# A change to a kernel

A Trainium2 kernel in raw Bass for eight cores. Each change is traced through the code before it is run; then its result is given, and at the end why.

## The inputs

From the reference program:

~~~python
D_MODEL = 1024
BATCH = 8
SEQ = 2048
DEPTH = 1
DEC_BATCH = 128
DEC_SEQ = 8
PAST_LEN = 16384
MIX_WIDTH = D_MODEL
RET_WIDTH = MIX_WIDTH // 2
RET_HEADS = 4
RET_HD = RET_WIDTH // RET_HEADS
CONV_WIDTH = MIX_WIDTH - RET_WIDTH
CONV_K = 3
RET_CHUNK = 128
ROPE_BASE = 10000.0
D_FF = ((8 * D_MODEL + 3 * 256 - 1) // (3 * 256)) * 256
IN_COLS = 4 * RET_WIDTH + 3 * CONV_WIDTH
NORM_EPS = 1e-6
GN_EPS = 1e-5
def setup_inputs(seed: int = 0) -> dict:
    key = jax.random.key(seed)
    ks = jax.random.split(key, 16)
    f32 = jnp.float32
    nrm = lambda k, s, sc: jax.random.normal(k, s, f32) * sc
    return {
        "x_prompt": nrm(ks[0], (BATCH, SEQ, D_MODEL), 1.0),
        "x_sample": nrm(ks[1], (DEC_BATCH, DEC_SEQ, D_MODEL), 1.0),
        "state_conv": nrm(ks[2], (DEPTH, DEC_BATCH, CONV_K - 1, CONV_WIDTH), 1.0),
        "state_ret": nrm(ks[3], (DEPTH, DEC_BATCH, RET_HEADS, RET_HD, RET_HD), 0.5),
        "norm1_g": 1.0 + nrm(ks[4], (DEPTH, D_MODEL), 0.01),
        "w_in": nrm(ks[5], (DEPTH, D_MODEL, IN_COLS), D_MODEL ** -0.5),
        "conv_w": nrm(ks[6], (DEPTH, CONV_K, CONV_WIDTH), 0.5),
        "ret_gn_g": 1.0 + nrm(ks[7], (DEPTH, RET_WIDTH), 0.01),
        "w_out": nrm(ks[8], (DEPTH, MIX_WIDTH, D_MODEL), MIX_WIDTH ** -0.5),
        "norm2_g": 1.0 + nrm(ks[9], (DEPTH, D_MODEL), 0.01),
        "w_gate": nrm(ks[10], (DEPTH, D_MODEL, D_FF), D_MODEL ** -0.5),
        "w_up": nrm(ks[11], (DEPTH, D_MODEL, D_FF), D_MODEL ** -0.5),
        "w_down": nrm(ks[12], (DEPTH, D_FF, D_MODEL), D_FF ** -0.5),
        "norm_f_g": 1.0 + nrm(ks[13], (D_MODEL,), 0.01),
    }
~~~

## The kernel

This version passes the check below. Parts that the changes do not touch are left out, as marked.

~~~python
import numpy as np
from contextlib import ExitStack
import concourse.bass as bass
import concourse.mybir as mybir
from concourse.bass_utils import run_bass_kernel_spmd
F32 = mybir.dt.float32
BF16 = mybir.dt.bfloat16
AF = mybir.ActivationFunctionType
ALU = mybir.AluOpType
D = 1024
SEQ = 2048
NCORES = 8
DEC_PER = 16
DEC_SEQ = 8
PAST_LEN = 16384
H = 4
HD = 128
CW = 512
DFF = 2816
NFC = 22
INC = 3584
NT = 17
SMP = 16
EPS = 1e-6
GN_EPS = 1e-5
NGU = 11
HB = DEC_PER // 2
HALF_POS = SEQ // 2
SOON = 4
LATER = 10
GUQ = 704
MIX = [[0, 1, 2, 3], [4, 5, 6, 7], [8, 9, 10, 11], [12, 13, 14, 15], [SMP]]
FFN = [[0, 1, 2, 3], [4, 5, 6, 7], [8, 9, 10], [11, 12, 13], [14, 15, SMP]]
BQ, BK, BV, BG, BB, BC, BX = range(7)
CONV_BLK = (BC, BX, BB)
LOAD_ORDER = (BQ, BK, BV, BG, BC, BX, BB)
FIRST = ("K0 X0*2 Y0 K0 X0 P0 Y0 X0 K0 P0 Y0 X4 P0 Y0 K0*6 P0 Y4 Q0*3 P4 Q0 Q4 Q0*4 Q4 R0.00 Q0 X1 Q0 R0.01 Q0 Y1 Q0 R0.02 Q4 P1 "
         "G0 R0.10 G0 Z4 G0 X1 R0.03 G0 Y1 R0.11 G4 R0.04 P1 C0 R0.12 C0*2 X1 C0 R0.20 C4 Y1 R0.13 "
         "R0.21 C0*2 R0.22 P1 C0 R0.14 C0 R0.30 X1 C0*2 R0.31 R0.23 C0 Y1 C0 R0.32 C4 R0.24 C4 P1 R0.33 ")
MIDDLE = ("Qn Xm {0} Qn {1} Ym Qn {0} Gn Pm Gn Rn.00 Gn*2 Rn.01 J4 Qn Xm Qn Rn.02 Ym Qn S4 Bo W0 Bo Pm J4 Rn.03 Bo No Rn.10 Bo "
          "Rn.04 Mo Qn No Rn.11 Qn Mo Ho Qn Rn.12 Xm S4 Bo Ho W0 Bo Ym Bo Rn.13 Rn.20 No Bo J4 Pm Mo Qn Rn.14 No Qn Rn.21 Mo W0 "
          "Qn Ho Cn Rn.22 Xm Cn Ho S4 Cn Rn.30 Ym Cn Rn.23 Cn J4 Rn.31 Cn Rn.24 W0 Cn Rn.32 Cn Pm Cn Rn.33 Cn S4 Cn Rn.34 Cn ")
LAST = ("Q3*3 S4 G3*2 R3.00 G3 S4 G3 R3.01 Q3 S4 Q3 R3.02 Q3 B2 V4 B2 R3.03 B2 N2 R3.10 B2 R3.04 M2 Q3 N2 R3.11 Q3 M2 "
        "H2 Q3 R3.12 B2 L0 H2 B2*2 R3.13 R3.20 N2 B2 M2 Q3 R3.14 N2 Q3 R3.21 M2 Q3 H2 C3 R3.22 C3 L0*3 H2 C3 R3.30 B4*2 "
        "C3 R3.23 C3 R3.31 N4 C3 R3.24 C3 R3.32 M4 C3*2 R3.33 H4 C3*2 R3.34 C3 ")
DRAIN = ("F0*4 L0*5 B3*2 F0*2 V3 N3 B3*2 F0 M3 F0 N3 H3 B3*2 M3 F0*2 N3 H3 B3*2 L0*2 W0*2 M3 F0*2 H3 N3 F0*2 M3 F0*2 H3 "
# ... lines 47 to 60 left out
        name, _, times = word.partition("*")
# ... lines 62 to 64 left out
        for _ in range(int(times or 1)):
# ... lines 66 to 69 left out
WORK = _work()
def qstep(g, k):
    if g == 4:
        return k, 0
    return (k // 4, k % 4) if g == 0 else (k % 3, k // 3)
def cstep(g, k):
    if g == 4:
        return None, k
    if g == 0:
        return (k, 0) if k < 4 else ((k - 4) // 2, 1 + k % 2)
    return k // 3, k % 3
def dstep(b, k):
    return (k % 4, k // 4) if b == 0 else (k // 2, k % 2)
def _count():
    bank, tp, so, oo, xo, no, ro, eo = {}, {}, {}, {}, {}, {}, {}, {}
    def b(key):
        bank[key] = len(bank)
    for st, g, k in WORK:
        T = MIX[g] if st not in "FDEU" else FFN[g]
# ... lines 89 to 137 left out
            s, half = dstep(g, k)
            b(("d", T[s], half))
        elif st == "E":
            eo[T[k]] = len(eo)
    return bank, tp, so, oo, xo, no, ro, eo
BANK, TP, SO, OO, XO, NO, RO, EO = _count()
BY_ON = sorted(OO, key=OO.get)
BY_X = sorted(XO, key=XO.get)
BY_N = sorted(NO, key=NO.get)
BY_ROT = sorted(RO, key=RO.get)
def _const_tables():
    half = HD // 2
    inv = (np.float32(10000.0) ** (-(np.arange(half, dtype=np.float32)) / np.float32(half))).astype(np.float32)
    gam = 1.0 - 2.0 ** (-5.0 - np.arange(H, dtype=np.float64))
    tabs = np.zeros((NT, 2, 128, 512), np.float32)
    p = np.arange(128)
    for t in range(NT):
        if t != SMP:
            pos = (128 * t + p).astype(np.float32)
            power = 128.0 * t + p + 1.0 - HALF_POS
        else:
            pos = (PAST_LEN + (p % DEC_SEQ)).astype(np.float32)
            power = (p % DEC_SEQ) + 1.0 - DEC_SEQ
        ang = (pos[:, None] * inv[None, :]).astype(np.float32).astype(np.float64)
        for i, scale in enumerate((gam[None, :] ** power[:, None], gam[None, :] ** (-power[:, None]) * (HD ** -0.5))):
            tabs[t, i, :, 0:256] = (np.cos(ang)[:, None, :] * scale[:, :, None]).reshape(128, 256)
            tabs[t, i, :, 256:512] = (np.sin(ang)[:, None, :] * scale[:, :, None]).reshape(128, 256)
    j = p[:, None]
    i = p[None, :]
    mask_p = (j <= i).astype(np.float32)
    mask_s = ((j <= i) & (j // DEC_SEQ == i // DEC_SEQ)).astype(np.float32)
    m1 = (p[:, None] // DEC_SEQ == np.arange(DEC_PER)[None, :]).astype(np.float32)
    return tabs, mask_p, mask_s, m1, gam ** float(SEQ - HALF_POS), gam ** float(DEC_SEQ)
def build_program():
    _, _, _, _, g_end, g_smp = _const_tables()
    nc = bass.Bass("TRN2", target_bir_lowering=False)
    def din(name, shape, dt=F32):
        return nc.dram_tensor(name, list(shape), dt, kind="ExternalInput").ap()
    def dout(name, shape, dt=F32):
        return nc.dram_tensor(name, list(shape), dt, kind="ExternalOutput").ap()
    def dtmp(name, shape, dt):
        return nc.dram_tensor(name, list(shape), dt, kind="Internal").ap()
    x_d = din("x", [NT * 128, D])
    sc_d = din("sconv", [2 * DEC_PER, CW])
    sr_d = din("sret", [DEC_PER, H, HD, HD])
    w_in_d = din("w_in", [D, INC])
    w_out_d = din("w_out", [D, D])
    w_gate_d = din("w_gate", [D, DFF])
    w_up_d = din("w_up", [D, DFF])
    w_down_d = din("w_down", [DFF, D])
    g1b_d = din("g1b", [128, D])
    g2b_d = din("g2b", [128, D])
    gfb_d = din("gfb", [128, D])
    gngT_d = din("gngT", [128, 4])
    cwT_d = din("cwT", [128, 4, 3])
    tabs_d = din("tabs", [NT, 2, 128, 512])
    maskp_d = din("mask_p", [128, 128])
    masks_d = din("mask_s", [128, 128])
    m1_d = din("m1", [128, DEC_PER])
    ident_d = din("ident", [128, 128])
    y_d = dout("y", [NT * 128, D])
    convp_d = dout("convp", [2, CW])
    retp_d = dout("retp", [H, HD, HD])
    convs_d = dout("convs", [2 * DEC_PER, CW])
    rets_d = dout("rets", [DEC_PER, H, HD, HD])
    gate_s = dtmp("gate_s", [D, DFF], BF16)
    up_s = dtmp("up_s", [D, DFF], BF16)
    x2_s = dtmp("x2_s", [NT, 128, D], F32)
    h2_s = dtmp("h2_s", [NT, 128, D], BF16)
    with ExitStack() as st:
        def sb(stack, name, shape, dt=F32):
            return stack.enter_context(nc.sbuf_tensor(name, [128] + list(shape), dt))
        def sem(name):
            return st.enter_context(nc.semaphore(name))
# ... lines 212 to 222 left out
        bnag = sb(st, "bnag", [H, 2])
        gvar = sb(st, "gvar", [H])
# ... lines 225 to 229 left out
        with ExitStack() as mix:
# ... lines 231 to 237 left out
            Rf = [sb(mix, "Rf%d" % i, [HB, HD]) for i in range(2)]
            Vblk = sb(mix, "Vblk", [HB, HD], BF16)
            qf = sb(mix, "qf", [H, 128])
            xTs = sb(mix, "xTs", [H, 128])
            h1s = sb(mix, "h1s", [8, 128], BF16)
            oTs = sb(mix, "oTs", [8, 128], BF16)
            sgTs = sb(mix, "sgTs", [4, 128], BF16)
            Ccps = sb(mix, "Ccps", [4, 128])
            us = sb(mix, "us", [4 * DEC_PER, 2 + DEC_SEQ])
            STs = sb(mix, "STs", [H, 128], BF16)
            h1T.append(sb(mix, "h1T1", [8, 512], BF16))
            tab = [sb(mix, "tab%d" % i, [512]) for i in range(4)]
            ra = [sb(mix, "ra%d" % i, [512]) for i in range(2)]
            rm = [sb(mix, "rm%d" % i, [512]) for i in range(2)]
            Ccp = [sb(mix, "Ccp%d" % i, [512]) for i in range(4)]
            u = sb(mix, "u", [2 + 512])
            oT = sb(mix, "oT", [8, 512], BF16)
            qk_tok = sb(mix, "qk_tok", [5, 2, 512], BF16)
            v_tok = sb(mix, "v_tok", [5, 512], BF16)
            sgT = sb(mix, "sgT", [4, 512], BF16)
            qkT = sb(mix, "qkT", [8, 128], BF16)
            ST = sb(mix, "ST", [H, 128], BF16)
            on = sb(mix, "on", [512], BF16)
# ... lines 261 to 264 left out
            maskp = sb(mix, "maskp", [128])
# ... lines 266 to 280 left out
        banks = [st.enter_context(nc.psum_tensor("pb%d" % i, [128, 512], F32)) for i in range(4)]
        pS = st.enter_context(nc.psum_tensor("pS", [128, 4, 128], F32))
        pO = st.enter_context(nc.psum_tensor("pO", [128, 4, 128], F32))
        pI = st.enter_context(nc.psum_tensor("pI", [128, 4, 128], F32))
        pT = st.enter_context(nc.psum_tensor("pT", [128, 8, 128], BF16))
        id_in, g1_in, g2_in, gf_in, const_in = sem("id_in"), sem("g1_in"), sem("g2_in"), sem("gf_in"), sem("const_in")
        w_in_in = [sem("w_in_in%d" % i) for i in range(7)]
        w_out_in = sem("w_out_in")
        gate_cast = [sem("gate_cast%d" % i) for i in range(4)]
        up_cast = [sem("up_cast%d" % i) for i in range(4)]
        gu_in = [sem("gu_in%d" % j) for j in range(NGU)]
        wdn_in = [sem("wdn_in%d" % i) for i in range(2)]
        xin_in = [sem("xin_in%d" % i) for i in range(2)]
        x_first = [sem("x_first%d" % i) for i in range(3)]
        xr_in = [sem("xr_in%d" % i) for i in range(2)]
        xb_in = [sem("xb_in%d" % i) for i in range(4)]
        tab_in = [sem("tab_in%d" % i) for i in range(4)]
        rf_in = [sem("rf_in%d" % i) for i in range(2)]
        h2T_in, sc_in = sem("h2T_in"), sem("sc_in")
        x2_out = [sem("x2_out%d" % i) for i in range(2)]
        rf_out = [sem("rf_out%d" % i) for i in range(2)]
        y_out = [sem("y_out%d" % i) for i in range(4)]
        h2_out, cvp_out, cvs_out, rp_out = sem("h2_out"), sem("cvp_out"), sem("cvs_out"), sem("rp_out")
        bank_full = [sem("bank_full%d" % i) for i in range(4)]
        pt_full, s_full, o_full, i_full = sem("pt_full"), sem("s_full"), sem("o_full"), sem("i_full")
        bank_free = [sem("bank_free%d" % i) for i in range(4)]
        pt_free, s_free, o_free = sem("pt_free"), sem("s_free"), sem("o_free")
        sq_done = [sem("sqx_done"), sem("sqh_done"), sem("sqy_done")]
# ... lines 309 to 313 left out
        block = st.enter_context(nc.Block())
        def filled(e, key):
            n = BANK[key]
            e.wait_ge(bank_full[n % 4], n // 4 + 1)
            return banks[n % 4]
        def drained(e, key):
            n = BANK[key]
            e.wait_ge(bank_free[n % 4], n // 4 + 1)
        def free_sem(key):
            return bank_free[BANK[key] % 4]
        def turned(e, key):
            e.wait_ge(pt_full, TP[key] + 1)
        def turned_out(e, key):
            e.wait_ge(pt_free, TP[key] + 1)
        def h1(g):
            return h1s if g == 4 else h1T[g % 2]
        def slot(t):
            return 4 if t == SMP else t % 4
        def cols(t):
            return slice(0, 128) if t == SMP else slice(128 * (t % 4), 128 * (t % 4) + 128)
        def before(seq, t):
            i = seq.index(t)
            return seq[i - 1] if i else None
        def x_buf(i):
            if 2 <= i < 5:
                return (xr[0][:, :], xr[1][:, :], Rf[0][:, :, :].rearrange("p b v -> p (b v)"))[i - 2], x_first[i - 2], 16
            n = i if i < 2 else i - 3
            return xin[n % 2][:, :], xin_in[n % 2], 16 * (n // 2 + 1)
        def last_conv(g):
            return ("c", 4, None, 2) if g == 4 else ("c", g, 3, 2)
        def tensor_program(pe):
            def bank_for(key):
                n = BANK[key]
                if n >= 4:
                    pe.wait_ge(bank_free[n % 4], n // 4)
                return banks[n % 4], bank_full[n % 4]
            def dense(key, chunks, N):
                bk, done = bank_for(key)
                for i, (lhsT, rhs) in enumerate(chunks):
                    ins = pe.matmul(bk[:, 0:N], lhsT=lhsT, rhs=rhs, start=(i == 0), stop=(i == len(chunks) - 1))
                ins.then_inc(done, 1)
            def dense4(key, w):
                bk, done = bank_for(key)
                for c in range(4):
                    for kc in range(8):
                        ins = pe.matmul(bk[:, c * 128:(c + 1) * 128], lhsT=w[:, kc, c * 128:(c + 1) * 128],
                                        rhs=h1s[:, kc, :], start=(kc == 0), stop=(kc == 7))
                ins.then_inc(done, 1)
            def turn(key, count, src):
                n = TP[key]
                if n:
                    pe.wait_ge(pt_free, n)
                for a in range(count):
                    ins = pe.transpose(out=pT[:, a, :], in_=src(a), identity=identb[:, :])
                ins.then_inc(pt_full, 1)
            pe.wait_ge(identb_done, 1)
            for stage, g, k in WORK:
                T = MIX[g] if stage not in "FD" else FFN[g]
                N = 128 * len(T)
# ... lines 373 to 412 left out
                elif stage == "R":
                    s, r = divmod(k, 5)
                    t = T[s]
                    if r == 0:
                        pe.wait_ge(qk_done, max(RO[t, BQ], RO[t, BK]) + 1)
                        turn(("qk", t), 8, lambda a: qk_tok[:, slot(t), a // 4, (a % 4) * 128:(a % 4 + 1) * 128])
                    elif r == 1:
# ... lines 420 to 446 left out
                elif stage == "S":
                    if k == 0:
                        pe.wait_ge(qk_done, RO[SMP, BK] + 1)
                        turn(("qk", SMP), 8, lambda a: qk_tok[:, 4, a // 4, (a % 4) * 128:(a % 4 + 1) * 128])
                    elif k == 1:
# ... lines 452 to 512 left out
        def scalar_program(act):
            prior = []
            def square(kind, n, col, src):
                if prior:
                    act.wait_ge(*prior.pop())
                prior.append((sq_done[kind], n + 1))
                c = kind * NT + col
                act.activation(out=junk[:, :], in_=src, func=AF.Square, scale=1.0 / 32.0,
                               accum_out=ss[:, c:c + 1]).then_inc(sq_done[kind], 1)
            act.wait_ge(pool_own, 1)
            act.activation(out=junk[:, 0:4], in_=mhalf[:, :], func=AF.Silu).then_inc(warm, 1)
            prior.append((warm, 1))
            def normed(t):
                act.wait_ge(gn_done, OO[t] + 1)
                prior_tile = before(BY_ON, t)
                if prior_tile is not None:
                    turned(act, ("on", prior_tile))
                for h in range(4):
                    ins = act.activation(out=on[:, h * 128:(h + 1) * 128], in_=pO[:, h, :], func=AF.Identity,
                                         scale=grstd[:, h:h + 1], bias=gnmr[:, h:h + 1])
                ins.then_inc(o_free, 1)
            for stage, g, k in WORK:
                T = MIX[g] if stage not in "FDEU" else FFN[g]
                N = 128 * len(T)
# ... lines 537 to 541 left out
                elif stage == "P":
                    t = T[k]
                    turned(act, ("x", t))
                    act.activation(out=h1(g)[:, :, cols(t)], in_=pT[:, :, :], func=AF.Copy).then_inc(pt_free, 1)
                elif stage == "Q":
                    blk, s = qstep(g, k)
                    t = T[s]
                    if blk == BV:
                        bk = filled(act, ("q", t, BV))
                        if 4 <= t < SMP:
                            act.wait_ge(i_full, t - 3)
                        act.activation(out=v_tok[:, slot(t), :], in_=bk[:, :], func=AF.Copy).then_inc(free_sem(("q", t, BV)), 1)
                elif stage == "G":
                    bk = filled(act, ("g", g, k))
                    if g == 4:
                        act.activation(out=sgTs[:, :, :], in_=bk[:, :], func=AF.Silu).then_inc(free_sem(("g", 4, 0)), 1)
                    else:
                        if k == 0 and g:
                            turned_out(act, ("on", MIX[g - 1][-1]))
                        act.activation(out=sgT[:, k, :], in_=bk[:, :], func=AF.Silu).then_inc(free_sem(("g", g, k)), 1)
                elif stage == "C":
                    cc, i = cstep(g, k)
                    if i == 0:
# ... lines 565 to 567 left out
                        dst = Ccps[:, :, :] if g == 4 else Ccp[cc][:, :]
                        act.activation(out=dst, in_=bk[:, :], func=AF.Copy).then_inc(free_sem(("c", g, cc, 0)), 1)
                elif stage == "R":
                    s, r = divmod(k, 5)
                    t = T[s]
                    if r == 0:
                        turned(act, ("qk", t))
                        act.activation(out=qkT[:, :, :], in_=pT[:, :, :], func=AF.Copy).then_inc(pt_free, 1)
                    elif r == 2:
                        act.wait_ge(i_full, t + 1)
                        if t < 15:
                            act.activation(out=Rbf[:, :, :], in_=pI[:, :, :], func=AF.Copy).then_inc(rbf_done, 1)
                        else:
                            for h in range(4):
# ... lines 582 to 585 left out
                elif stage == "S":
                    if k == 0:
                        turned(act, ("qk", SMP))
                        act.activation(out=qkT[:, :, :], in_=pT[:, :, :], func=AF.Copy)
                        act.activation(out=qf[:, :, :], in_=pT[:, 0:4, :], func=AF.Copy).then_inc(pt_free, 1)
                    elif 2 <= k < 10:
                        it = k - 2
                        h, c0 = it // 2, (it % 2) * 64
                        bk = filled(act, ("xt", it))
                        act.activation(out=xTs[:, h, c0:c0 + 64], in_=bk[:, 0:64], func=AF.Copy,
                                       scale=float(g_smp[h])).then_inc(free_sem(("xt", it)), 1)
                    elif k == 11:
                        normed(SMP)
# ... lines 599 to 606 left out
                elif stage == "H":
                    t = T[k]
                    turned(act, ("h", t))
                    if NO[t]:
                        act.wait_ge(h2_out, 16 * NO[t])
                    act.activation(out=h2st[:, :, :], in_=pT[:, :, :], func=AF.Copy).then_inc(pt_free, 1)
                    turned_out(act, ("h", t))
                    act.dma_start(out=h2_s[t], in_=h2st[:, :, :].rearrange("p kc n -> p (kc n)")).then_inc(h2_out, 16)
                elif stage == "F" and k % 2 == 0:
# ... lines 616 to 619 left out
                    elif g:
                        drained(act, ("f", g - 1, NFC - 2 + fc, 1))
                    act.activation(out=sgg[fc % 2][:, 0:N], in_=bk[:, 0:N], func=AF.Silu).then_inc(free_sem(("f", g, fc, 0)), 1)
                elif stage == "E":
                    t = T[k]
# ... lines 625 to 627 left out
        def vector_program(dve):
            owned = [0]
            def mark(ins):
                owned[0] += 1
                ins.then_inc(own, 1)
            def settle():
                dve.wait_ge(own, owned[0])
            def spread(t):
# ... lines 636 to 647 left out
                dve.wait_ge(ag_done, n + 1)
            def gated(t, dst, gate):
                turned(dve, ("on", t))
                for h in range(4):
                    ins = dve.scalar_tensor_tensor(out=dst[:, h, cols(t)], in0=pT[:, h, :], scalar=gngT[:, h:h + 1],
                                                   in1=gate[:, h, cols(t)], op0=ALU.mult, op1=ALU.mult)
                ins.then_inc(pt_free, 1)
            def taps(out, src, cc, L):
                mark(dve.tensor_scalar(out=out, in0=src(2), scalar1=cwT[:, cc, 2:3], scalar2=None, op0=ALU.mult))
                for j in (1, 0):
                    settle()
                    mark(dve.scalar_tensor_tensor(out=out, in0=src(j), scalar=cwT[:, cc, j:j + 1], in1=out,
                                                  op0=ALU.mult, op1=ALU.add))
# ... lines 661 to 663 left out
            for stage, g, k in WORK:
                T = MIX[g] if stage not in "FDEU" else FFN[g]
                N = 128 * len(T)
# ... lines 667 to 674 left out
                elif stage == "Z":
                    bk = filled(dve, "z")
                    dve.wait_ge(const_in, 80)
                    dve.tensor_copy(out=us[:, :, 0:2], in_=bk[:, 0:128].rearrange("p (b j) -> p b j", j=2)
                                    ).then_inc(free_sem("z"), 1)
                    drained(dve, "z")
                elif stage == "Q":
                    blk, s = qstep(g, k)
                    t = T[s]
                    if blk != BV:
                        i = RO[t, blk]
                        bk = filled(dve, ("q", t, blk))
                        dve.wait_ge(tab_in[i % 4], 16 * (i // 4 + 1))
                        if i >= 2:
                            dve.wait_ge(qk_done, i - 1)
                        cos = tab[i % 4][:, 0:256].rearrange("p (h d) -> p h d", h=4).unsqueeze(2).to_broadcast([128, 4, 2, 64])
                        sin = tab[i % 4][:, 256:512].rearrange("p (h d) -> p h d", h=4).unsqueeze(2).to_broadcast([128, 4, 2, 64])
                        ps4 = bk[:, :].rearrange("p (h t d) -> p h t d", h=4, t=2)
                        dve.tensor_tensor(out=ra[i % 2][:, :].rearrange("p (h t d) -> p h t d", h=4, t=2), in0=ps4, in1=cos,
                                          op=ALU.mult)
                        dve.tensor_tensor(out=rm[i % 2][:, :].rearrange("p (h t d) -> p h t d", h=4, t=2),
                                          in0=ps4[:, :, ::-1, :], in1=sin, op=ALU.mult).then_inc(free_sem(("q", t, blk)), 1)
                elif stage == "C" and g == 4:
                    cc, i = cstep(g, k)
                    u3 = us[:, :, :].rearrange("p (c b) l -> p c b l", c=4)
                    if i == 1:
                        drained(dve, ("c", 4, None, 0))
                        bk = filled(dve, ("c", 4, None, 1))
                        dve.tensor_tensor(out=us[:, :, 2:10], in0=bk[:, :].rearrange("p (b l) -> p b l", l=DEC_SEQ),
                                          in1=Ccps[:, :, :].rearrange("p c (b l) -> p (c b) l", l=DEC_SEQ),
                                          op=ALU.mult).then_inc(free_sem(("c", 4, None, 1)), 1)
                        drained(dve, ("c", 4, None, 1))
                        for c in range(4):
                            taps(Ccps[:, c, :].rearrange("p (b l) -> p b l", l=DEC_SEQ),
                                 lambda j: u3[:, c, :, j:j + DEC_SEQ], c, DEC_SEQ)
                        dve.tensor_copy(out=convT[:, :, :].rearrange("p c (b j) -> p (c b) j", j=2),
                                        in_=us[:, :, DEC_SEQ:DEC_SEQ + 2]).then_inc(convT_done, 1)
                    elif i == 2:
                        bk = filled(dve, ("c", 4, None, 2))
                        settle()
                        dve.tensor_tensor(out=oTs[:, 4:8, :], in0=bk[:, :].rearrange("p (c n) -> p c n", c=4),
                                          in1=Ccps[:, :, :], op=ALU.mult).then_inc(free_sem(("c", 4, None, 2)), 1)
                elif stage == "C":
                    cc, i = cstep(g, k)
# ... lines 719 to 724 left out
                    elif i == 1:
# ... lines 726 to 730 left out
                        dve.tensor_tensor(out=u[:, 2:514], in0=bk[:, :], in1=Ccp[cc][:, :],
                                          op=ALU.mult).then_inc(free_sem(("c", g, cc, 1)), 1)
                        drained(dve, ("c", g, cc, 1))
                        settle()
# ... lines 735 to 745 left out
                    else:
                        bk = filled(dve, ("c", g, cc, 2))
                        settle()
                        dve.tensor_tensor(out=oT[:, 4 + cc, :], in0=bk[:, :], in1=Ccp[cc][:, :],
                                          op=ALU.mult).then_inc(free_sem(("c", g, cc, 2)), 1)
                elif stage == "V":
                    nr = 32 if g == 4 else 2
                    bk = filled(dve, ("v", g))
                    dst = convs_o if g == 4 else convp_o
                    dve.tensor_copy(out=dst[0:nr, :, :], in_=bk[0:nr, :].rearrange("p (c n) -> p c n", c=4)).then_inc(free_sem(("v", g)), 1)
                elif stage == "R":
                    s, r = divmod(k, 5)
                    t = T[s]
                    if r == 1:
                        dve.wait_ge(s_full, SO[t] + 1)
                        dve.tensor_tensor(out=ST[:, :, :], in0=pS[:, :, :],
                                          in1=maskp[:, :].unsqueeze(1).to_broadcast([128, 4, 128]),
                                          op=ALU.mult).then_inc(s_free, 1)
                    elif r == 2:
                        spread(t)
                    elif r == 4:
                        drained(dve, ("g", g, 3))
                        gated(t, oT, sgT)
                elif stage == "S":
# ... lines 770 to 774 left out
                    elif 2 <= k < 10:
                        it = k - 2
                        for q4 in range(2):
                            bk = filled(dve, ("st", it, q4))
                            part = Rf[it % 2][:, 4 * q4:4 * q4 + 4, :]
                            dve.scalar_tensor_tensor(out=part, in0=part, scalar=float(g_smp[it // 2]),
                                                     in1=bk[:, :].rearrange("p (b v) -> p b v", b=4),
                                                     op0=ALU.mult, op1=ALU.add).then_inc(free_sem(("st", it, q4)), 1)
                    elif k == 10:
                        spread(SMP)
# ... lines 785 to 787 left out
                elif stage == "B":
# ... lines 789 to 793 left out
                    part = xr[n % 2][:, half * 512:(half + 1) * 512]
                    dve.tensor_tensor(out=part, in0=bk[:, :], in1=part, op=ALU.add).then_inc(free_sem(("o", t, half)), 1)
                elif stage == "M":
                    t = T[k]
# ... lines 798 to 804 left out
                elif stage == "F" and k % 2:
# ... lines 806 to 808 left out
                    dve.tensor_tensor(out=aT[:, fc, 0:N], in0=bk[:, 0:N], in1=sgg[fc % 2][:, 0:N],
                                      op=ALU.mult).then_inc(free_sem(("f", g, fc, 1)), 1)
                elif stage == "D":
                    s, half = dstep(g, k)
                    bk = filled(dve, ("d", T[s], half))
                    dve.wait_ge(xb_in[s], 16 * sum(s < len(FFN[b]) for b in range(g + 1)))
                    part = xr[s][:, half * 512:(half + 1) * 512]
                    dve.tensor_tensor(out=part, in0=bk[:, :], in1=part, op=ALU.add).then_inc(free_sem(("d", T[s], half)), 1)
                elif stage == "U":
                    t = T[k]
# ... lines 819 to 823 left out
        def gpsimd_program(pool):
            owned = [0]
            def mark(ins):
                owned[0] += 1
                ins.then_inc(pool_own, 1)
            def settle():
                pool.wait_ge(pool_own, owned[0])
            def load_w_in(blk):
                pool.dma_start(out=w_in[blk][:, :, :], in_=w_in_d[:, blk * 512:(blk + 1) * 512].rearrange("(kc p) n -> p kc n", p=128)
                               ).then_inc(w_in_in[blk], 16)
            def power(kind, n, t):
                c = kind * NT + t
                pool.wait_ge(sq_done[kind], n + 1)
                mark(pool.tensor_scalar(out=ms[:, c:c + 1], in0=ss[:, c:c + 1], scalar1=EPS, scalar2=None, op0=ALU.add))
                settle()
                pool.tensor_tensor(out=rstd[:, c:c + 1], in0=ms[:, c:c + 1], in1=mhalf[:, 0:1],
                                   op=ALU.pow).then_inc(rs_done[kind], 1)
            def head_norm(t):
                n = OO[t]
                pool.wait_ge(ag_done, n + 1)
                if n:
                    pool.wait_ge(o_free, n)
                pool.tensor_scalar(out=gvar[:, :], in0=bnag[:, :, 1], scalar1=GN_EPS, scalar2=None, op0=ALU.add)
                mark(pool.tensor_scalar(out=gnmr[:, :], in0=bnag[:, :, 0], scalar1=-1.0, scalar2=None, op0=ALU.mult))
                settle()
                mark(pool.tensor_tensor(out=grstd[:, :], in0=gvar[:, :], in1=mhalf[:, :], op=ALU.pow))
                settle()
                pool.tensor_tensor(out=gnmr[:, :], in0=gnmr[:, :], in1=grstd[:, :], op=ALU.mult).then_inc(gn_done, 1)
            mark(pool.memset(mhalf[:, :], -0.5))
            settle()
            for stage, g, k in WORK:
                T = MIX[g] if stage not in "FDEU" else FFN[g]
# ... lines 856 to 864 left out
                elif stage == "Q":
                    blk, s = qstep(g, k)
                    t = T[s]
                    if blk != BV:
                        i = RO[t, blk]
                        drained(pool, ("q", t, blk))
                        if 4 <= t < SMP:
                            pool.wait_ge(i_full, t - 3)
                        dst = qk_tok[:, slot(t), int(blk == BK), :].rearrange("p (h t d) -> p h t d", h=4, t=2)
                        ra4 = ra[i % 2][:, :].rearrange("p (h t d) -> p h t d", h=4, t=2)
                        rm4 = rm[i % 2][:, :].rearrange("p (h t d) -> p h t d", h=4, t=2)
                        pool.tensor_tensor(out=dst[:, :, 0, :], in0=ra4[:, :, 0, :], in1=rm4[:, :, 0, :], op=ALU.subtract)
                        pool.tensor_tensor(out=dst[:, :, 1, :], in0=ra4[:, :, 1, :], in1=rm4[:, :, 1, :],
                                           op=ALU.add).then_inc(qk_done, 1)
                elif stage == "R" and k % 5 == 2:
                    head_norm(T[k // 5])
                elif stage == "J":
                    it = k
                    h, b0 = it // 2, (it % 2) * HB
                    if it == 0:
                        drained(pool, ("q", SMP, BV))
                        pool.wait_ge(const_in, 80)
                    else:
                        filled(pool, ("st", it - 1, 1))
# ... lines 889 to 898 left out
                elif stage == "W" and k < 8:
                    src, dst, cast = ((w_gate_d, gate_s, gate_cast), (w_up_d, up_s, up_cast))[k % 2]
                    part = slice(GUQ * (k // 2), GUQ * (k // 2) + GUQ)
                    pool.dma_start(out=dst[:, part], in_=src[:, part]).then_inc(cast[k // 2], 16)
                elif stage == "W":
                    half = k - 8
                    if half == 0:
                        filled(pool, ("o", 15, 1))
                        pool.wait_ge(rp_out, 16)
                    pool.dma_start(out=wdn[:, :, half * 512:(half + 1) * 512],
                                   in_=w_down_d[:, half * 512:(half + 1) * 512].rearrange("(fc p) n -> p fc n", p=128)
                                   ).then_inc(wdn_in[half], 16)
        def sync_program(sp):
            def load_gu(j):
                if j == 0:
                    filled(sp, ("g", 3, 3))
                elif j < 4:
                    filled(sp, ("q", 15, BV))
                elif j == 4:
                    filled(sp, last_conv(3))
                    drained(sp, last_conv(3))
                elif j == 8:
                    sp.wait_ge(qk_done, len(RO))
                elif j == 9:
                    filled(sp, ("o", 15, 1))
                for tt, (src, cast) in enumerate(((gate_s, gate_cast), (up_s, up_cast))):
                    for part in {j * 256 // GUQ, (j * 256 + 255) // GUQ}:
                        sp.wait_ge(cast[part], 16)
                    sp.dma_start(out=gu[j][:, :, tt, :], in_=src[:, j * 256:(j + 1) * 256].rearrange("(kc p) n -> p kc n", p=128)
                                 ).then_inc(gu_in[j], 16)
            def load_x(i):
                dst, arrived, _ = x_buf(i)
                t = BY_X[i]
                sp.dma_start(out=dst, in_=x_d[t * 128:(t + 1) * 128, :]).then_inc(arrived, 16)
            def load_xr(n):
                t = BY_N[n]
                sp.dma_start(out=xr[n % 2][:, :], in_=x_d[t * 128:(t + 1) * 128, :]).then_inc(xr_in[n % 2], 16)
            def load_tab(i):
                t, blk = BY_ROT[i]
                sp.dma_start(out=tab[i % 4][:, :], in_=tabs_d[t, int(blk == BK)]).then_inc(tab_in[i % 4], 16)
            def load_state(it):
                h, b0 = it // 2, (it % 2) * HB
                sp.dma_start(out=Rf[it % 2][:, :, :], in_=sr_d[b0:b0 + HB, h, :, :].rearrange("b d v -> d b v")
                             ).then_inc(rf_in[it % 2], 16)
            def at_once(stage, g, k):
                T = MIX[g] if stage not in "FDEU" else FFN[g]
                if stage == "Y":
                    i = XO[T[k]]
                    sp.wait_ge(hb0_done, i + 1)
                    if i < 2 or 5 <= i < NT - 2:
                        load_x(i + 5 if i < 2 else i + 2)
                    elif i < 4:
                        load_xr(i - 2)
                    elif i == 4:
                        sp.dma_start(out=g2b[:, :], in_=g2b_d).then_inc(g2_in, 16)
                        load_state(1)
                        load_state(0)
                elif stage == "Q":
                    blk, s = qstep(g, k)
                    if blk != BV and RO[T[s], blk] + 4 < len(RO):
                        drained(sp, ("q", T[s], blk))
                        load_tab(RO[T[s], blk] + 4)
                elif stage == "L":
                    load_gu(k)
                elif stage == "F" and g == 0 and k == 0:
                    filled(sp, ("o", SMP, 1))
                    for i in range(2):
                        sp.wait_ge(rf_out[i], 64)
                    sp.wait_ge(cvs_out, 16)
                    sp.wait_ge(h2_out, 16 * (NO[3] + 1))
                    sp.dma_start(out=h2T[:, :, :, :], in_=h2_s[0:4].rearrange("t p (kc n) -> p t kc n", kc=8)).then_inc(h2T_in, 16)
                    sp.dma_start(out=gfb[:, :], in_=gfb_d).then_inc(gf_in, 16)
                elif stage == "D" and k == 0 and g < 4:
                    filled(sp, ("f", g, NFC - 1, 1))
                    T = FFN[g + 1]
# ... lines 974 to 976 left out
                elif stage == "F" and k >= 28 and k % 4 == 0 and (k - 28) // 4 < len(T):
# ... lines 978 to 981 left out
                    else:
                        sp.wait_ge(hb3_done, NT)
                        for i in range(2):
                            sp.wait_ge(x2_out[i], 16 * ((NT + 1 - i) // 2))
                    sp.dma_start(out=xr[s][:, :], in_=x2_s[T[s]]).then_inc(xb_in[s], 16)
            def soon(stage, g, k):
                T = MIX[g] if stage not in "FDEU" else FFN[g]
# ... lines 989 to 1012 left out
                    sp.dma_start(out=y_d[t * 128:(t + 1) * 128, :], in_=xr[k][:, :]).then_inc(y_out[k], 16)
            def later(stage, g, k):
                if stage == "S" and 2 <= k < 8:
                    it = k - 2
                    sp.wait_ge(rf_out[it % 2], 16 * (it // 2 + 1))
                    load_state(it + 2)
            load_x(0)
            sp.dma_start(out=identf[:, :], in_=ident_d).then_inc(id_in, 16)
            sp.dma_start(out=g1b[:, :], in_=g1b_d).then_inc(g1_in, 16)
            for i in range(1, 5):
                load_x(i)
            for i in range(4):
                load_tab(i)
            sp.dma_start(out=sc_tok[0:32, :, :], in_=sc_d.rearrange("b (c n) -> b c n", c=4)).then_inc(sc_in, 16)
            for dst, src in ((maskp[:, :], maskp_d), (masks[:, :], masks_d), (gngT[:, :], gngT_d), (cwT[:, :, :], cwT_d),
                             (m1c[:, :], m1_d)):
                sp.dma_start(out=dst, in_=src).then_inc(const_in, 16)
            for n in range(len(WORK) + LATER):
                if n < len(WORK):
                    at_once(*WORK[n])
                if SOON <= n < len(WORK) + SOON:
                    soon(*WORK[n - SOON])
# ... lines 1035 to 1048 left out
_CACHE = {}
def kernel(x_prompt, x_sample, state_conv, state_ret, norm1_g, w_in, conv_w, ret_gn_g, w_out, norm2_g,
           w_gate, w_up, w_down, norm_f_g):
    f = lambda a: np.ascontiguousarray(np.asarray(a, dtype=np.float32))
    x_prompt, x_sample, state_conv, state_ret = f(x_prompt), f(x_sample), f(state_conv), f(state_ret)
    if "nc" not in _CACHE:
        _CACHE["nc"] = build_program()
        _CACHE["consts"] = _const_tables()
    nc = _CACHE["nc"]
    tabs, mask_p, mask_s, m1, _, _ = _CACHE["consts"]
    shared = {
        "w_in": f(w_in)[0], "w_out": f(w_out)[0], "w_gate": f(w_gate)[0], "w_up": f(w_up)[0],
        "w_down": f(w_down)[0],
        "g1b": np.ascontiguousarray(np.broadcast_to(f(norm1_g)[0][None, :], (128, D))),
        "g2b": np.ascontiguousarray(np.broadcast_to(f(norm2_g)[0][None, :], (128, D))),
        "gngT": np.ascontiguousarray(f(ret_gn_g)[0].reshape(4, 128).T),
        "cwT": np.ascontiguousarray(f(conv_w)[0].reshape(3, 4, 128).transpose(2, 1, 0)),
        "gfb": np.ascontiguousarray(np.broadcast_to(f(norm_f_g)[None, :], (128, D))),
        "tabs": tabs, "mask_p": mask_p, "mask_s": mask_s, "m1": m1,
        "ident": np.eye(128, dtype=np.float32),
    }
    in_maps = []
    for c in range(NCORES):
        xs = x_sample[c * DEC_PER:(c + 1) * DEC_PER].reshape(DEC_PER * DEC_SEQ, D)
        m = dict(shared)
        m["x"] = np.ascontiguousarray(np.concatenate([x_prompt[c], xs], 0))
        m["sconv"] = np.ascontiguousarray(state_conv[0, c * DEC_PER:(c + 1) * DEC_PER].reshape(2 * DEC_PER, CW))
        m["sret"] = np.ascontiguousarray(state_ret[0, c * DEC_PER:(c + 1) * DEC_PER])
        in_maps.append(m)
    res = run_bass_kernel_spmd(nc, in_maps, core_ids=list(range(NCORES)))
    R = res.results
# ... lines 1080 to 1088 left out
~~~

## The check

Each version is built for the chip and then run in the instruction-level simulator with its race detector on. The run must end, and the outputs must be finite and agree with the reference within bounds. A version can fail by a data race, a semaphore race, a deadlock, NaN or inf, wrong values, a read of memory that it has not written, or a refusal by the build. The simulator fills memory that was never written with NaN and refuses most reads of bytes that still belong to an earlier tile. The race detector takes semaphore waits and drains, with what follows from them, as order. Queue order serves between TensorE's matmuls and transposes, except in the row-tile case below; on another engine it does not order a compute instruction's write after an earlier compute instruction's read, whatever the distance. It also counts as data races, when nothing orders them, two engines on one PSUM bank and 32-partition quadrant, reads included; two matmuls from different row tiles of one tiling mode into one bank and quadrant; and two Pool instructions in which different Q7 cores both read or both write the same 16 partitions, the cores being counted from each operand's start partition. A wait on an engine's compute instruction covers its earlier compute instructions. Most reads of SBUF or PSUM bytes last written under another tensor's name are refused, padding included.

## Change 1, to the kernel above

~~~diff
--- before.py
+++ after.py
@@ -144,12 +144,13 @@
 BY_ON = sorted(OO, key=OO.get)
 BY_X = sorted(XO, key=XO.get)
 BY_N = sorted(NO, key=NO.get)
-BY_ROT = sorted(RO, key=RO.get)
 def _const_tables():
     half = HD // 2
     inv = (np.float32(10000.0) ** (-(np.arange(half, dtype=np.float32)) / np.float32(half))).astype(np.float32)
     gam = 1.0 - 2.0 ** (-5.0 - np.arange(H, dtype=np.float64))
-    tabs = np.zeros((NT, 2, 128, 512), np.float32)
+    cs = np.zeros((128, NT, 2, 64), np.float32)
+    sig = np.zeros((128, NT, H), np.float32)
+    geps = np.zeros((128, NT, H), np.float32)
     p = np.arange(128)
     for t in range(NT):
         if t != SMP:
@@ -159,17 +160,18 @@
             pos = (PAST_LEN + (p % DEC_SEQ)).astype(np.float32)
             power = (p % DEC_SEQ) + 1.0 - DEC_SEQ
         ang = (pos[:, None] * inv[None, :]).astype(np.float32).astype(np.float64)
-        for i, scale in enumerate((gam[None, :] ** power[:, None], gam[None, :] ** (-power[:, None]) * (HD ** -0.5))):
-            tabs[t, i, :, 0:256] = (np.cos(ang)[:, None, :] * scale[:, :, None]).reshape(128, 256)
-            tabs[t, i, :, 256:512] = (np.sin(ang)[:, None, :] * scale[:, :, None]).reshape(128, 256)
+        cs[:, t, 0, :] = np.cos(ang)
+        cs[:, t, 1, :] = np.sin(ang)
+        sig[:, t, :] = gam[None, :] ** (-power[:, None]) * (HD ** -0.5)
+        geps[:, t, :] = GN_EPS * gam[None, :] ** (-2.0 * power[:, None])
     j = p[:, None]
     i = p[None, :]
     mask_p = (j <= i).astype(np.float32)
     mask_s = ((j <= i) & (j // DEC_SEQ == i // DEC_SEQ)).astype(np.float32)
     m1 = (p[:, None] // DEC_SEQ == np.arange(DEC_PER)[None, :]).astype(np.float32)
-    return tabs, mask_p, mask_s, m1, gam ** float(SEQ - HALF_POS), gam ** float(DEC_SEQ)
+    return cs, sig, geps, mask_p, mask_s, m1, gam ** float(SEQ - HALF_POS), gam ** float(DEC_SEQ)
 def build_program():
-    _, _, _, _, g_end, g_smp = _const_tables()
+    _, _, _, _, _, _, g_end, g_smp = _const_tables()
     nc = bass.Bass("TRN2", target_bir_lowering=False)
     def din(name, shape, dt=F32):
         return nc.dram_tensor(name, list(shape), dt, kind="ExternalInput").ap()
@@ -190,7 +192,9 @@
     gfb_d = din("gfb", [128, D])
     gngT_d = din("gngT", [128, 4])
     cwT_d = din("cwT", [128, 4, 3])
-    tabs_d = din("tabs", [NT, 2, 128, 512])
+    cs_d = din("cs", [128, NT, 2, 64])
+    sig_d = din("sig", [128, NT, H])
+    geps_d = din("geps", [128, NT, H])
     maskp_d = din("mask_p", [128, 128])
     masks_d = din("mask_s", [128, 128])
     m1_d = din("m1", [128, DEC_PER])
@@ -246,7 +250,9 @@
             us = sb(mix, "us", [4 * DEC_PER, 2 + DEC_SEQ])
             STs = sb(mix, "STs", [H, 128], BF16)
             h1T.append(sb(mix, "h1T1", [8, 512], BF16))
-            tab = [sb(mix, "tab%d" % i, [512]) for i in range(4)]
+            cs = sb(mix, "cs_sb", [NT, 2, 64])
+            sig = sb(mix, "sig_sb", [NT, H])
+            geps = sb(mix, "geps_sb", [NT, H])
             ra = [sb(mix, "ra%d" % i, [512]) for i in range(2)]
             rm = [sb(mix, "rm%d" % i, [512]) for i in range(2)]
             Ccp = [sb(mix, "Ccp%d" % i, [512]) for i in range(4)]
@@ -294,7 +300,8 @@
         x_first = [sem("x_first%d" % i) for i in range(3)]
         xr_in = [sem("xr_in%d" % i) for i in range(2)]
         xb_in = [sem("xb_in%d" % i) for i in range(4)]
-        tab_in = [sem("tab_in%d" % i) for i in range(4)]
+        cs_in = [sem("cs_in%d" % i) for i in range(2)]
+        decay_in = sem("decay_in")
         rf_in = [sem("rf_in%d" % i) for i in range(2)]
         h2T_in, sc_in = sem("h2T_in"), sem("sc_in")
         x2_out = [sem("x2_out%d" % i) for i in range(2)]
@@ -550,7 +557,11 @@
                         bk = filled(act, ("q", t, BV))
                         if 4 <= t < SMP:
                             act.wait_ge(i_full, t - 3)
-                        act.activation(out=v_tok[:, slot(t), :], in_=bk[:, :], func=AF.Copy).then_inc(free_sem(("q", t, BV)), 1)
+                        act.wait_ge(decay_in, 32)
+                        for h in range(4):
+                            ins = act.activation(out=v_tok[:, slot(t), h * 128:(h + 1) * 128], in_=bk[:, h * 128:(h + 1) * 128],
+                                                 func=AF.Copy, scale=sig[:, t, h:h + 1])
+                        ins.then_inc(free_sem(("q", t, BV)), 1)
                 elif stage == "G":
                     bk = filled(act, ("g", g, k))
                     if g == 4:
@@ -684,11 +695,11 @@
                     if blk != BV:
                         i = RO[t, blk]
                         bk = filled(dve, ("q", t, blk))
-                        dve.wait_ge(tab_in[i % 4], 16 * (i // 4 + 1))
+                        dve.wait_ge(cs_in[int(t >= 4)], 16)
                         if i >= 2:
                             dve.wait_ge(qk_done, i - 1)
-                        cos = tab[i % 4][:, 0:256].rearrange("p (h d) -> p h d", h=4).unsqueeze(2).to_broadcast([128, 4, 2, 64])
-                        sin = tab[i % 4][:, 256:512].rearrange("p (h d) -> p h d", h=4).unsqueeze(2).to_broadcast([128, 4, 2, 64])
+                        cos = cs[:, t, 0, :].unsqueeze(1).unsqueeze(1).to_broadcast([128, 4, 2, 64])
+                        sin = cs[:, t, 1, :].unsqueeze(1).unsqueeze(1).to_broadcast([128, 4, 2, 64])
                         ps4 = bk[:, :].rearrange("p (h t d) -> p h t d", h=4, t=2)
                         dve.tensor_tensor(out=ra[i % 2][:, :].rearrange("p (h t d) -> p h t d", h=4, t=2), in0=ps4, in1=cos,
                                           op=ALU.mult)
@@ -843,7 +854,8 @@
                 pool.wait_ge(ag_done, n + 1)
                 if n:
                     pool.wait_ge(o_free, n)
-                pool.tensor_scalar(out=gvar[:, :], in0=bnag[:, :, 1], scalar1=GN_EPS, scalar2=None, op0=ALU.add)
+                pool.wait_ge(decay_in, 32)
+                pool.tensor_tensor(out=gvar[:, :], in0=bnag[:, :, 1], in1=geps[:, t, :], op=ALU.add)
                 mark(pool.tensor_scalar(out=gnmr[:, :], in0=bnag[:, :, 0], scalar1=-1.0, scalar2=None, op0=ALU.mult))
                 settle()
                 mark(pool.tensor_tensor(out=grstd[:, :], in0=gvar[:, :], in1=mhalf[:, :], op=ALU.pow))
@@ -933,9 +945,9 @@
             def load_xr(n):
                 t = BY_N[n]
                 sp.dma_start(out=xr[n % 2][:, :], in_=x_d[t * 128:(t + 1) * 128, :]).then_inc(xr_in[n % 2], 16)
-            def load_tab(i):
-                t, blk = BY_ROT[i]
-                sp.dma_start(out=tab[i % 4][:, :], in_=tabs_d[t, int(blk == BK)]).then_inc(tab_in[i % 4], 16)
+            def load_cs(i):
+                part = slice(0, 4) if i == 0 else slice(4, NT)
+                sp.dma_start(out=cs[:, part, :, :], in_=cs_d[:, part, :, :]).then_inc(cs_in[i], 16)
             def load_state(it):
                 h, b0 = it // 2, (it % 2) * HB
                 sp.dma_start(out=Rf[it % 2][:, :, :], in_=sr_d[b0:b0 + HB, h, :, :].rearrange("b d v -> d b v")
@@ -953,11 +965,6 @@
                         sp.dma_start(out=g2b[:, :], in_=g2b_d).then_inc(g2_in, 16)
                         load_state(1)
                         load_state(0)
-                elif stage == "Q":
-                    blk, s = qstep(g, k)
-                    if blk != BV and RO[T[s], blk] + 4 < len(RO):
-                        drained(sp, ("q", T[s], blk))
-                        load_tab(RO[T[s], blk] + 4)
                 elif stage == "L":
                     load_gu(k)
                 elif stage == "F" and g == 0 and k == 0:
@@ -1019,10 +1026,12 @@
             load_x(0)
             sp.dma_start(out=identf[:, :], in_=ident_d).then_inc(id_in, 16)
             sp.dma_start(out=g1b[:, :], in_=g1b_d).then_inc(g1_in, 16)
+            load_cs(0)
+            for dst, src in ((sig[:, :, :], sig_d), (geps[:, :, :], geps_d)):
+                sp.dma_start(out=dst, in_=src).then_inc(decay_in, 16)
             for i in range(1, 5):
                 load_x(i)
-            for i in range(4):
-                load_tab(i)
+            load_cs(1)
             sp.dma_start(out=sc_tok[0:32, :, :], in_=sc_d.rearrange("b (c n) -> b c n", c=4)).then_inc(sc_in, 16)
             for dst, src in ((maskp[:, :], maskp_d), (masks[:, :], masks_d), (gngT[:, :], gngT_d), (cwT[:, :, :], cwT_d),
                              (m1c[:, :], m1_d)):
@@ -1055,7 +1064,7 @@
         _CACHE["nc"] = build_program()
         _CACHE["consts"] = _const_tables()
     nc = _CACHE["nc"]
-    tabs, mask_p, mask_s, m1, _, _ = _CACHE["consts"]
+    cs, sig, geps, mask_p, mask_s, m1, _, _ = _CACHE["consts"]
     shared = {
         "w_in": f(w_in)[0], "w_out": f(w_out)[0], "w_gate": f(w_gate)[0], "w_up": f(w_up)[0],
         "w_down": f(w_down)[0],
@@ -1064,7 +1073,7 @@
         "gngT": np.ascontiguousarray(f(ret_gn_g)[0].reshape(4, 128).T),
         "cwT": np.ascontiguousarray(f(conv_w)[0].reshape(3, 4, 128).transpose(2, 1, 0)),
         "gfb": np.ascontiguousarray(np.broadcast_to(f(norm_f_g)[None, :], (128, D))),
-        "tabs": tabs, "mask_p": mask_p, "mask_s": mask_s, "m1": m1,
+        "cs": cs, "sig": sig, "geps": geps, "mask_p": mask_p, "mask_s": mask_s, "m1": m1,
         "ident": np.eye(128, dtype=np.float32),
     }
     in_maps = []
~~~

### Trace

1. The hunks, in order.
 - `BY_ROT` goes. `_const_tables` returns `cs` [128,17,2,64], `sig` [128,17,4] and `geps` [128,17,4] in place of `tabs`.
 - `build_program` unpacks eight values, and the DRAM inputs `cs`, `sig`, `geps` replace `tabs`.
 - SBUF: four `tab` buffers go; `cs_sb`, `sig_sb`, `geps_sb` come at the same place in `mix`.
 - Semaphores: `tab_in[0..3]` go; `cs_in[0..1]` and `decay_in` come.
 - ScalarE stage Q: one V copy becomes four head copies with `scale=sig[:, t, h:h+1]`.
 - VectorE stage Q: the cos and sin views come from `cs`.
 - Pool `head_norm`: the constant eps becomes `geps[:, t, :]`.
 - Sync: `load_tab` and its `drained` waits go; `load_cs` and two decay loads come.
 - `kernel`: eight values are unpacked, three tables passed.

2. Is the algebra still right? Before, q carried gam^P(i), and k carried gam^-P(j) times HD^-0.5. Now q and k carry neither, and `sig` puts gam^-P(j)·HD^-0.5 on v. The product k·v, and so the state in `pI`, is unchanged. The head output is now o' = o·gam^-P(i), so its variance is var·gam^-2P. Adding `GN_EPS * gam ** (-2.0 * power)` gives exactly gam^-2P·(var + GN_EPS). The factor leaves in the normalisation, and the mean scales the same way through `gnmr`.

3. Sample tile: P = (p%8) + 1 - 8. The true state term is gam^(i+1)·q·R0; times gam^-(i+1-8) that is gam^8·q·R0. The printed `xTs` copy applies `scale=float(g_smp[h])`, which is gam^8, and q in `qf` is now unscaled. The two agree. The new state is `g_smp`·Rf plus k·v with v scaled by gam^(7-j), as it must be. The `Vblk` lines are left out (889 to 898); the printed names give no second table.

4. Do the magnitudes fit? Head 0 has gam = 0.96875, with ln about -0.03175. P runs from -1023 to 1024.
 - `sig` runs from about 7e-16 to 1.2e13, which bf16 holds with its eight-bit exponent.
 - `geps` at P = -1023 is 1e-5·e^-65, about 6e-34, above the smallest normal fp32 of 1.2e-38. At P = 1024 it is about 1.7e23.
 - The variance of o' lies near 6e-29 at the start and above 1e28 at the end. The power -0.5 gives about 1e14 and below 1e-14.
 - The masked scores are now plain q·k, tens at most.
 No overflow and no lost eps. Relative bf16 rounding moves from k to v at the same size.

5. The Q stage on VectorE: `cs[:, t, 0, :]` is [128,64]; two `unsqueeze(1)` give [128,1,1,64], broadcast to [128,4,2,64]. That is three free dims, as `ps4` has, with strides 0, 0, 1. The frequency does not depend on the head, so one row serves four. One input is in PSUM and one in SBUF, which the Trainium skill's PSUM page allows (at most one tensor input from PSUM).

6. Who writes `cs` before the read? `load_cs(0)` fills tiles 0 to 3 and adds 16 to `cs_in[0]`; `load_cs(1)` fills 4 to 16 and adds 16 to `cs_in[1]`. The reader has `dve.wait_ge(cs_in[int(t >= 4)], 16)`: t=0 waits on 0, t=9 on 1, SMP=16 on 1. Each semaphore has one DMA, and the Trainium skill's DMA page says that the full 16 means all data landed. `cs` is written once, so no write follows a read inside the mixer. The removed `drained(sp, ...)` guarded only the reuse of `tab`.

7. `decay_in`: two DMAs of 16 make 32, and both readers wait for 32, so no partial sum of different increments can satisfy either. Sync issues them with no wait in front, so neither ScalarE nor Pool can be held for ever by them.

8. V copies: each has a [128,1] fp32 SBUF scale and a [128,128] PSUM input. The ScalarE page of the Trainium skill gives scale as an immediate or a per-partition pointer; `normed` passes such a scale with `Identity`, and here the function is `Copy`, whose printed use has a float. The skill names no bar on a pointer scale for it. Only the fourth copy increments `free_sem`; a wait on a compute instruction covers the engine's earlier compute instructions, so PE cannot refill the bank or read `v_tok` early. The overwrite of `v_tok` keeps `i_full >= t-3`.

9. `head_norm`: `gvar`, `bnag[:, :, 1]` and `geps[:, t, :]` are all [128,4] in SBUF, legal on Pool. The previous reader of `gvar` is the pow, which is marked and settled before the next call. The new add is not marked, but the marked `gnmr` instruction after it is settled before the pow. All operands start at partition 0, so each Q7 core keeps its own rows.

10. Removed waits on sync: did a later load lean on them? `load_x` and `load_xr` have `hb0_done`; `load_gu` has its own `filled` or `drained`; the casts have theirs. The `soon` lines are left out in part and cannot be judged. `load_gu(1..3)` has `filled(sp, ("q", 15, BV))`, the last Q work of group 3 (k=11 gives (2,3)).

11. Space and overlay: `tab` was 8192 bytes; the new set is 8704 + 272 + 272 = 9248, a growth of 1056 bytes plus any padding. The total cannot be formed, as lines 212 to 222, 225 to 229, 231 to 237, 261 to 264 and 266 to 280 are left out. The later mixer buffers move up by that much, while the FFN buffers reuse the mixer space. Can a `gu` load hit `geps` while tile 15 still needs it?

12. For j >= 4, sync has passed `drained(sp, last_conv(3))`, that is ("c",3,3,2), k=11. The tail of LAST reads `R3.32 M4 C3*2 R3.33 H4 C3*2 R3.34 C3`, so the final C3 follows R3.34 on VectorE. R3.34 is `gated(15)`, which waits for the transposed `on`; that follows `normed(15)`, which waits for `gn_done`, after Pool read `geps`. So any `gu[4]` or later lands after all reads of `cs`, `sig` and `geps`. For j >= 8 `qk_done` is complete. Beside the casts, `gu[0..3]` wait only for w_in matmuls; buffers declared before `tab` do not move. Whether other FFN buffers reach a shifted one depends on the left-out lines.

13. Unpacking: `_const_tables` returns eight values and both users take eight. DRAM `cs` and SBUF `cs_sb` have different names, and every printed use of `tab`, `tab_in` and `BY_ROT` is gone.

14. Weighing: the riskiest new access is the late `geps` read in shifted space, closed by `drained(sp, last_conv(3))` behind `gated(15)`. The pointer scale on `Copy`, the unseen space total and the unseen FFN layout remain as small risks. The forecast is a pass.

Verdict before the run: it passes the check (chance of passing: 82 in 100).

### Result

The version failed with a data race.

~~~text
RaceCondition: Single-core race (core 0)
READ(maskp) without proper synchronization with prior op WRITE(maskp) that updates const_in to 16, but this READ only waited on const_in >= 0. The prior op is SDMA packets on HWDGE queue of SP (qSPDynamicHW) engines 0,1,2,3,4,5,6,7,8,9,10,11,12,13,14,15 (#12 on engine 0).
Prior Instruction I-8853 :  SP DMACopy out=[dt.float32@maskp_set:[[128, 128], [1, 128]]] in=[dt.float32@mask_p_set:[[128, 128], [1, 128]]] queue=qSPDynamicHW mode=Copy oob_is_err=True cce_op=AluOpType.bypass single_packet=False ant_dge_precooked=True  update:S[const_in]+=16
Current Instruction I-6823 : DVE TensorTensor out=[dt.bfloat16@ST_set:[[512, 128], [1, 512]]] in=[dt.float32@pS_set:[[512, 128], [1, 512]], dt.float32@maskp_set:[[128, 128], [0, 4], [1, 128]]] op=AluOpType.mult  update:S[s_free]++1
~~~

## Trying a fix

The message says that the VectorE product into `ST` (I-6823) reads `maskp` without any wait on `const_in`, whose 16 the SP load I-8853 adds. In `FIRST`, `R0.01` comes before `Z4`, which holds the first printed `dve.wait_ge(const_in, 80)`. Before the change, rotations 4 to 9 preceded `R0.01` and waited for 32 on `tab_in`. Those second table loads were issued after the constants, and their strongly ordered increments on all 16 engines implied that `maskp` had landed. The new `dve.wait_ge(cs_in[int(t >= 4)], 16)` names loads issued before it. A repair can supply all 80 of `const_in` before the first mask read; VectorE itself is the place, since moving the loads would leave that order implicit. Printed uses of `gngT` and `cwT` follow `Z4`.

~~~diff
--- before.py
+++ after.py
@@ -769,4 +769,5 @@
                     t = T[s]
                     if r == 1:
+                        dve.wait_ge(const_in, 80)
                         dve.wait_ge(s_full, SO[t] + 1)
                         dve.tensor_tensor(out=ST[:, :, :], in0=pS[:, :, :],
~~~

Five loads of 16 make 80, so the wait covers `maskp` whole before `R0.01` and, by program order, every later constant read on VectorE. Sync issues the five without a wait in front, so no deadlock follows, and no space is added. The remaining risk is a second fault hidden by the first: another order that the removed table loads carried in left-out lines, the pointer scale with `Copy`, or the shifted overlay. These seem unlikely, and a pass is expected. Chance of passing: 86 in 100.

The patched version passed the check.

The run confirms that waiting for all five constant loads cures the reported fault, and no further fault showed; the patched version was not run on a chip. The wait stands at every prompt tile, but once passed it cannot hold again. Nothing of the change is given up. By the printed code, one such wait before VectorE's `WORK` loop would also cover these reads, though it would hold earlier VectorE work as well; it was not run. In the cause, "waited for 32" is true of rotations 4 to 7; `16 * (i // 4 + 1)` gives 48 for 8 and 9.

## Why change 1 failed

By the Trainium skill's DMA page, landing is known from a load's full count, or from a later load's strongly ordered increments on the same engines, which land only after every earlier write there. Before the change the second cover held: `load_tab(4)` was issued at rotation 0, behind the constant loads. On a chip the read could take stale bytes; the long lead makes that improbable, and it was not run.

The trace in hindsight. Step 10 went wrong. It asked "did a later load lean on them?" and looked only at sync's loads, never at which VectorE reads leaned on the removed `dve.wait_ge(tab_in[i % 4], 16 * (i // 4 + 1))`. Step 6's "The removed `drained(sp, ...)` guarded only the reuse of `tab`" stands, since the patched version passes without those waits. What step 6 did not weigh is the cover that the removed table loads gave to loads issued before them.

No step visited the r=1 lines with `in1=maskp[:, :].unsqueeze(1)`, though the printed code shows `s_full` as their only wait and `R0.01` before `Z4` in `FIRST`. Step 14's "riskiest new access" was therefore misplaced; the fault lay in an old read that had lost its cover. The arithmetic of step 11 recounts correctly.

To carry over. When a change removes a stream of DMA loads and their semaphore waits, list every other load issued before them, on that queue or on another that the same DMA engines serve, and check that each of its readers still has a wait that covers it before its first read.
